# A change to a kernel

A Trainium2 kernel in Tile for eight cores. Each change is traced through the code before it is run; then its result is given, and at the end why.

## The inputs

From the reference program:

~~~python
D_MODEL = 1024
BATCH = 1
SEQ = 512
DEPTH = 2
DIFF_HEADS = 4
DIFF_HEAD_DIM = 64
DIFF_WIDTH = DIFF_HEADS * 2 * DIFF_HEAD_DIM
SB_HEADS = 8
SB_HEAD_DIM = 64
SB_WIDTH = SB_HEADS * SB_HEAD_DIM
IN_COLS = 3 * DIFF_WIDTH + 3 * SB_WIDTH + 2 * D_MODEL
FFN_HIDDEN = -(-(8 * D_MODEL) // (3 * 256)) * 256
Q_BLOCK = 128
ROPE_THETA = 10000.0
NORM_EPS = 1e-6
kernel_name = "hybrid_diffattn_stickbreaking_gated"
_drawn_inputs = setup_float32
def setup_float32(seed: int = 0) -> dict:
    key = jax.random.key(0)
    ks = jax.random.split(key, 14)
    f32 = jnp.float32
    nrm = lambda k, shape, scale: jax.random.normal(k, shape, f32) * scale
    return {
        "x": nrm(ks[0], (BATCH, SEQ, D_MODEL), 1.0),
        "norm_attn": 1.0 + nrm(ks[1], (DEPTH, D_MODEL), 0.02),
        "w_in": nrm(ks[2], (DEPTH, D_MODEL, IN_COLS), D_MODEL ** -0.5),
        "b_gate": nrm(ks[3], (DEPTH, 2 * D_MODEL), 0.02),
        "diff_lambda": nrm(ks[4], (DEPTH, 4, DIFF_HEAD_DIM), 0.1),
        "diff_subln": 1.0 + nrm(ks[5], (DEPTH, 2 * DIFF_HEAD_DIM), 0.02),
        "w_o_diff": nrm(ks[6], (DEPTH, DIFF_WIDTH, D_MODEL), DIFF_WIDTH ** -0.5),
        "w_o_sb": nrm(ks[7], (DEPTH, SB_WIDTH, D_MODEL), SB_WIDTH ** -0.5),
        "w_out": nrm(ks[8], (DEPTH, D_MODEL, D_MODEL), D_MODEL ** -0.5),
        "norm_ffn": 1.0 + nrm(ks[9], (DEPTH, D_MODEL), 0.02),
        "w_ffn_in": nrm(ks[10], (DEPTH, D_MODEL, 2 * FFN_HIDDEN), D_MODEL ** -0.5),
        "w_ffn_out": nrm(ks[11], (DEPTH, FFN_HIDDEN, D_MODEL), FFN_HIDDEN ** -0.5),
        "norm_final": 1.0 + nrm(ks[12], (D_MODEL,), 0.02),
    }
def setup_float32(seed=0):
    import zlib
    import numpy as np
    out = dict(_drawn_inputs(seed))
    spreads = {}
    factors = {'b_gate': 8.0, 'diff_subln': 4.787, 'norm_ffn': 2.958, 'norm_final': 2.889}
    for name, (base, spread) in spreads.items():
        noise = np.random.default_rng([zlib.crc32(name.encode()), seed]).standard_normal(out[name].shape)
        drawn = base * np.exp(spread * noise) if base else spread * noise
        out[name] = __import__('jax').numpy.asarray(drawn.astype(out[name].dtype))
    for name, factor in factors.items():
        out[name] = (out[name] * factor).astype(out[name].dtype)
    return out
def setup_inputs():
    return {k: jnp.asarray(v).astype(jnp.bfloat16) for k, v in setup_float32(0).items()}
~~~

## The kernel

This version passes the check below.

~~~python
import math
import ml_dtypes
import numpy as np
import concourse.bass as bass
from concourse import mybir
BF = mybir.dt.bfloat16
F32 = mybir.dt.float32
F16 = mybir.dt.float16
ALU = mybir.AluOpType
ACT = mybir.ActivationFunctionType
AX = mybir.AxisListType
P = 128
S = 512
D = 1024
T = 64
HID = 352
EPS = 1e-6
NEG = -1.0e30
KT = ((0, 128), (128, 128), (256, 96))
LE, SP, SL = "natural_log_exp_and_others", "softplus", "silu_and_others"
def input_shard_spec():
    ax = ("core_a", "core_b", "hbm")
    return {"x": (None, ax, None), "w_ffn_out": (None, ax, None)}
def _constants():
    r = np.arange(P)
    ident = np.eye(P)
    mq = np.where(r[None, :] > r[:, None], NEG, 0.0)
    mk = np.where(r[:, None] > r[None, :], NEG, 0.0)
    mks = np.where(r[:, None] >= r[None, :], NEG, 0.0)
    nu = np.where(r[:, None] >= r[None, :], -1.0, 0.0)
    rot = np.zeros((P, P))
    for b in (0, 64):
        for m in range(32):
            rot[b + m + 32, b + m] = -1.0
            rot[b + m, b + m + 32] = 1.0
    return np.concatenate([ident, mq, mk, mks, nu, rot], 1).astype(ml_dtypes.bfloat16)
def _rope():
    inv = 10000.0 ** (-np.arange(0, 64, 2, dtype=np.float64) / 64.0)
    ang = np.arange(S)[None, :] * inv[np.arange(P) % 32][:, None]
    return np.stack([np.cos(ang), np.sin(ang)], 1).astype(np.float16)
def _parity():
    t = np.zeros((8, P, 2), np.float32)
    for c in range(8):
        t[c, :, c % 2] = 1.0
    return t
def kernel(tc, ins, outs):
    nc = tc.nc
    out = outs[0]
    pid = nc.sync.partition_id()
    consts = _constants()
    c_id = nc.inline_tensor(np.ascontiguousarray(consts[:, 0:P]), name="c_id")
    c_const = nc.inline_tensor(np.ascontiguousarray(consts[:, P:]), name="c_const")
    c_rope = nc.inline_tensor(_rope(), name="c_rope")
    c_par = nc.inline_tensor(_parity(), name="c_par")
    NOSYNC = mybir.DependencyInfo(mybir.DependencyClass.NoSync, mybir.DependencyReason.DATA)
    SYNC = mybir.DependencyInfo(mybir.DependencyClass.Sync, mybir.DependencyReason.DATA)
    with (
        tc.sbuf_pool(name="cst", bufs=1) as cst,
        tc.sbuf_pool(name="wts", bufs=1) as wts,
        tc.sbuf_pool(name="rcv", bufs=1) as rcv,
        tc.sbuf_pool(name="act", bufs=1) as act,
        tc.sbuf_pool(name="tmp", bufs=1) as tmp,
        tc.psum_pool(name="ps", bufs=8) as psp,
    ):
        def bank(name, dtype=F32):
            return psp.tile([P, 512 if dtype == F32 else 1024], dtype, name=name, tag="bank")
        def table(name):
            nc.scalar.preload_act_table_set(name)
        lut = nc.scalar.activation
        pe = nc.tensor.matmul
        def pm(out_, lhsT, rhs, start=False):
            pe(out_, lhsT, rhs, start=start, stop=True, skip_group_check=True)
        order = tc.manual_schedule(engines={mybir.EngineType.PE, mybir.EngineType.Activation, mybir.EngineType.DVE})
        def flat(ap):
            return ap.rearrange("p a b -> p (a b)")
        x_tok = cst.tile([T, D], BF, name="x_tok")
        nc.sync.dma_start(out=x_tok[:], in_=ins["x"][0])
        ident_t = cst.tile([P, P], BF, name="ident_t")
        nc.scalar.dma_start(out=ident_t[:], in_=c_id[:])
        rows_a = cst.tile([16, P], BF, name="rows_a")
        nc.scalar.dma_start(out=rows_a[:], in_=ins["norm_attn"].rearrange("l (k p) -> (l k) p", p=P))
        table(LE)
        IDENT = ident_t[:]
        cc_t = cst.tile([P, 5, P], BF, name="cc_t")
        MQ, MK, MKS, NU, ROT = (cc_t[:, i, :] for i in range(5))
        fill_t = cst.tile([P, 4, P], BF, name="fill_t")
        ONES, MEAN, NONES, MDV = (fill_t[:, i, :] for i in range(4))
        warm = cst.tile([P, S], BF, name="warm")
        nc.vector.memset(warm[:], 0.0)
        for t_, v_ in ((MEAN, 1.0 / D), (ONES, 1.0), (NONES, -1.0), (MDV, 1.0 / P)):
            nc.vector.memset(t_, v_)
        epsc = cst.tile([P, 1], F32, name="epsc")
        onec = cst.tile([P, 1], F32, name="onec")
        onef = cst.tile([1, P], F32, name="onef")
        kzs = act.tile([P, S], BF, name="kzs")
        kzd = act.tile([P, S], BF, name="kzd")
        nc.vector.memset(epsc[:], EPS)
        nc.vector.memset(onec[:], 1.0)
        nc.vector.memset(onef[:], 1.0)
        nc.vector.memset(kzs[64:128, :], 0.0)
        nc.vector.memset(kzd[64:128, :], 0.0)
        vd = act.tile([P, 4, 129], BF, name="vd")
        nc.vector.memset(vd[:, :, 128:129], 1.0)
        def warm_up(n):
            ps = bank("warm_ps")
            for _ in range(n):
                pm(ps[:], IDENT, warm[:], True)
        chain = []
        def bulk(dst, src, after=None, depth=4):
            d = nc.sync.dma_start(out=dst, in_=src)
            if after is not None:
                tc.add_manual_dep(d.ins, after.ins.name, SYNC, reason="load order")
            if len(chain) >= depth:
                tc.add_manual_dep(d.ins, chain[-depth].ins.name, SYNC, reason="load order")
            chain.append(d)
            return d
        def win_views(l):
            src = ins["w_in"][l].rearrange("(k p) c -> p k c", p=P)
            return src, src.rearrange("p k (b c) -> p k b c", b=10)
        def load_win_qk(l, after=None, depth=4):
            w = wts.tile([P, 8, 448], BF, name="win")
            src, v10 = win_views(l)
            for d, b in ((128, 3), (192, 4), (0, 0), (64, 1)):
                bulk(w[:, :, d:d + 64], v10[:, :, b, bass.ds(pid * 64, 64)], after, depth)
            return w
        def load_win_v(l, w, after=None):
            src, v10 = win_views(l)
            for h in range(2):
                bulk(w[:, 4 * h:4 * h + 4, 256:384], v10[:, 4 * h:4 * h + 4, 2, bass.ds((pid // 2) * 128, 128)], after)
            bulk(w[:, :, 384:448], v10[:, :, 5, bass.ds(pid * 64, 64)])
        def load_win_g(l):
            src, v10 = win_views(l)
            g = wts.tile([P, 8, 256], BF, name="wing")
            for h in range(2):
                bulk(g[:, 4 * h:4 * h + 4, :], src[:, 4 * h:4 * h + 4, bass.ds(3072 + pid * 256, 256)])
            return g
        def small(dst, src):
            d = nc.sync.dma_start(out=dst, in_=src)
            tc.add_manual_dep(d.ins, chain[-1].ins.name, NOSYNC, reason="load order")
        def load_mat(nm, l, tag, n, after=None):
            t = wts.tile([P, n, D], BF, name=tag)
            v = ins[nm][l].rearrange("(k p) c -> p k c", p=P)
            for h in range(n):
                bulk(t[:, h, :], v[:, h, :], after)
            return t
        def load_ffn(l, after=None):
            a = wts.tile([P, 8, 2, HID], BF, name="wfi")
            v = ins["w_ffn_in"][l].rearrange("(k p) (b c) -> p k b c", p=P, b=2)
            for h in range(4):
                for b in range(2):
                    bulk(a[:, 2 * h:2 * h + 2, b, :], v[:, 2 * h:2 * h + 2, b, bass.ds(pid * HID, HID)], after)
            b = wts.tile([P, 3, D], BF, name="wfo")
            w = ins["w_ffn_out"][l]
            for t, (c0, cn) in enumerate(KT):
                bulk(b[0:cn, t, :], w[c0:c0 + cn, :])
            return a, b
        W = [dict(), dict()]
        W[0]["in"] = load_win_qk(0, None, 8)
        hr = [[rcv.tile([P, 2, 8, T], BF, name=f"hr{i}_{q}") for q in range(4)] for i in range(2)] * 2
        rr = [rcv.tile([P, 8, T], F32, name=f"rr{i}") for i in range(4)]
        rs = [[rcv.tile([P, 8, 2, T], BF, name=f"rs_{q}") for q in range(4)]] * 2
        gr = [[rcv.tile([P, 8, T], BF, name=f"gr{l}_{g}") for g in range(2)] for l in range(2)]
        osr = [rcv.tile([P, 8, T], BF, name=f"osr{l}") for l in range(2)]
        odr = [rcv.tile([P, 8, T], BF, name=f"odr{l}") for l in range(2)]
        yr = [rcv.tile([T, 8, 256], BF, name=f"yr{q}") for q in range(4)]
        shared = [t[:] for g in hr[0:2] + rs[0:1] + gr for t in g] + [t[:] for t in rr + osr + odr + yr]
        with tc.collective(replica_groups=[list(range(8))], shared_outs=shared, sems=40) as cc, order:
            sem_i = [0]
            def exchange(dst, src, **kw):
                s = cc.sems[sem_i[0]]
                sem_i[0] += 1
                inc = cc.remote_dma_broadcast_einops(dst, src, remote_sem=s, **kw)
                cc.wait_inc(s, inc, acquire=[dst])
            def to_tokens(dst, src):
                exchange(dst, src[:].rearrange("p (s f) -> p s f", s=8), rearrange="R p S f -> S p R f")
            class Gather:
                def __init__(self, i, gcol):
                    self.i, self.g = i, gcol
                    self.h = tmp.tile([P, 8, T], BF, name="h", bufs=2)
                    self.sq = tmp.tile([P, 8, T], BF, name="sq")
                def send(self, q):
                    exchange(hr[self.i][q][:], self.h[:, 2 * q:2 * q + 2, :], repeat="R p c f -> S p c R f")
                def square(self, x, j0, n):
                    lut(self.sq[:, j0:j0 + n, :], x[:, j0:j0 + n, :], ACT.Square)
                def stats(self, j0, n):
                    if j0 == 0:
                        self.ps = bank("nrm")
                    for j in range(j0, j0 + n):
                        pm(self.ps[:, 0:T], MEAN, self.sq[:, j, :], j == 0)
                def finish(self):
                    t_ = tmp.tile([P, T], F32, name="lnr")
                    r = tmp.tile([P, T], F32, name="rstd")
                    lut(t_[:], self.ps[:, 0:T], ACT.Ln, bias=epsc[:])
                    i_ = lut(r[:], t_[:], ACT.Exp, scale=-0.5)
                    exchange(rr[self.i][:], r[:], repeat="R p f -> S p R f")
                    return i_
            def gain(x, gcol, nm):
                g = tmp.tile([P, 8, T], F32, name=nm)
                nc.gpsimd.tensor_tensor(g[:], x[:], gcol.unsqueeze(2).broadcast_to([P, 8, T]), ALU.mult)
                return g
            cols = cst.tile([P, 42], F32, name="cols")
            pc = bank("pcol", BF)
            xt = act.tile([P, 8, T], F32, name="xt0")
            xp = bank("xp", BF)
            for j in range(8):
                nc.tensor.transpose(xp[:, j * T:(j + 1) * T], x_tok[:, j * P:(j + 1) * P], IDENT[0:T, 0:T])
            nc.tensor.transpose(pc[:, 0:16], rows_a[:], IDENT[0:16, 0:16])
            nc.vector.tensor_copy(cols[:, 0:16], pc[:, 0:16])
            G = Gather(0, cols[:, 0:8])
            for q in range(4):
                last_h = nc.vector.tensor_tensor(G.h[:, 2 * q:2 * q + 2, :], xp[:, 2 * q * T:(2 * q + 2) * T].rearrange("p (a b) -> p a b", a=2), cols[:, 2 * q:2 * q + 2].unsqueeze(2).broadcast_to([P, 2, T]), ALU.mult)
                G.send(q)
            lut(flat(G.sq[:]), xp[:, 0:512], ACT.Square)
            warm_up(3)
            G.stats(0, 8)
            nc.vector.tensor_copy(flat(xt[:]), xp[:, 0:512])
            got = G.finish()
            warm_up(2)
            d = nc.sync.dma_start(out=flat(cc_t[:]), in_=c_const[:])
            tc.add_manual_dep(d.ins, last_h.ins.name, SYNC, reason="load order")
            rope = cst.tile([P, 2, S], F16, name="rope")
            rows_b = cst.tile([26, P], BF, name="rows_b")
            lamr = cst.tile([1, 2, 4, 64], BF, name="lamr")
            par = cst.tile([P, 2], F32, name="par")
            rows2 = cst.tile([4, P], BF, name="rows2")
            load_win_v(0, W[0]["in"], got)
            bulk(rope[:], c_rope[:])
            small(par[:], c_par[bass.ds(pid, 1)].rearrange("o p c -> (o p) c"))
            W[0]["g"] = load_win_g(0)
            small(rows_b[0:16, :], ins["norm_ffn"].rearrange("l (k p) -> (l k) p", p=P))
            small(rows_b[16:24, :], ins["norm_final"].rearrange("(k p) -> k p", p=P))
            small(rows_b[24:26, :], ins["diff_subln"][:, :])
            for l in range(2):
                small(rows2[2 * l:2 * l + 2, :], ins["b_gate"][l, bass.ds(pid * 256, 256)].rearrange("(b p) -> b p", p=P))
            small(lamr[:], ins["diff_lambda"][:, :, :].unsqueeze(0))
            W[0]["os"] = load_mat("w_o_sb", 0, "wos", 4)
            W[0]["od"] = load_mat("w_o_diff", 0, "wod", 4)
            W[0]["out"] = load_mat("w_out", 0, "wout", 8)
            W[0]["ffn"] = load_ffn(0)
            class Proj:
                def __init__(self, l):
                    self.l = l
                    self.sb, self.df = bank("ps_sb"), bank("ps_df")
                def piece(self, q):
                    w = W[self.l]["in"]
                    for k in (2 * q, 2 * q + 1):
                        mv = hr[2 * self.l][q][:, k % 2]
                        pe(self.sb[:], w[:, k, 128:256], mv, start=k == 0, stop=k == 7)
                        pe(self.df[:], w[:, k, 0:128], mv, start=k == 0, stop=k == 7)
            subln = cst.tile([P, 2], F32, name="subln")
            nbias = cst.tile([P, 4], F32, name="nbias")
            lamc = cst.tile([P, 2], F32, name="lamc")
            sums = cst.tile([1, 4], F32, name="sums")
            esum = cst.tile([1, 4], F32, name="esum")
            nlam = cst.tile([1, 2], F32, name="nlam")
            lam_init = [0.8 - 0.6 * math.exp(-0.3 * l) for l in range(2)]
            def parameters(step):
                if step == 0:
                    pcb = bank("pcolb", BF)
                    nc.tensor.transpose(pcb[:, 0:26], rows_b[:], IDENT[0:26, 0:26])
                    nc.tensor.transpose(pcb[:, 32:36], rows2[:], IDENT[0:4, 0:4])
                    nc.vector.tensor_copy(cols[:, 16:42], pcb[:, 0:26])
                    nc.vector.tensor_scalar(nbias[:], pcb[:, 32:36], -1.0, None, ALU.mult)
                    for l in range(2):
                        nc.vector.tensor_scalar(subln[:, l:l + 1], cols[:, 40 + l:41 + l], 1.0 - lam_init[l], None, ALU.mult)
                    prod = cst.tile([1, 2, 2, 64], F32, name="prod")
                    nc.vector.tensor_tensor(prod[:], lamr[:, :, 0::2, :], lamr[:, :, 1::2, :], ALU.mult)
                    nc.vector.tensor_reduce(sums[:], prod[:].rearrange("o l a d -> o (l a) d"), AX.X, ALU.add)
                    lut(esum[:], sums[:], ACT.Exp)
                else:
                    for l in range(2):
                        nc.vector.scalar_tensor_tensor(nlam[:, l:l + 1], esum[:, 2 * l + 1:2 * l + 2], -lam_init[l], esum[:, 2 * l:2 * l + 1], ALU.add, ALU.subtract)
                    lp = bank("lamp")
                    pe(lp[:, 0:2], onef[:], nlam[:], start=True, stop=True)
                    nc.vector.tensor_copy(lamc[:], lp[:, 0:2])
            table(SP)
            pj = Proj(0)
            for q in range(4):
                pj.piece(q)
            for l in range(2):
                w = W[l]["in"]
                hq = hr[2 * l]
                ra = flat(rr[2 * l][:])
                vs = tmp.tile([P, 4, 2, 64], BF, name="vs")
                rtok = tmp.tile([P, 4], F32, name="rtok")
                rpar = tmp.tile([P, 4, 2], F32, name="rpar")
                def v_mm(h):
                    ps = bank(f"v{h}")
                    for u in range(2):
                        t = 2 * h + u
                        for k in range(8):
                            pm(ps[:, u * 192:u * 192 + 192], flat(hq[k // 2][:, k % 2, 2 * t:2 * t + 2, :]), w[:, k, 256:448], u == 0 and k == 0)
                    return ps
                def v_out(h, ps):
                    v3 = ps[:, 0:384].rearrange("p (t c) -> p t c", t=2)
                    t = slice(2 * h, 2 * h + 2)
                    nc.vector.tensor_tensor(vs[:, t], v3[:, :, 128:192].unsqueeze(2).broadcast_to([P, 2, 2, 64]), rpar[:, t].unsqueeze(3).broadcast_to([P, 2, 2, 64]), ALU.mult)
                    nc.vector.tensor_tensor(vd[:, t, 0:128], v3[:, :, 0:128], rtok[:, t].unsqueeze(2).broadcast_to([P, 2, P]), ALU.mult)
                qs = tmp.tile([P, S], BF, name="qs")
                got = nc.vector.tensor_tensor(qs[:], pj.sb[:], ra, ALU.mult)
                nc.vector.tensor_scalar(kzs[0:64, :], qs[64:128, :], 0.125, None, ALU.mult)
                qk = tmp.tile([P, S], BF, name="qk")
                nc.vector.tensor_tensor(qk[:], pj.df[:], ra, ALU.mult)
                if l == 1:
                    W[1]["od"] = load_mat("w_o_diff", 1, "wod", 4, got)
                    W[1]["out"] = load_mat("w_out", 1, "wout", 8)
                    W[1]["ffn"] = load_ffn(1)
                if l == 1:
                    va = v_mm(0)
                rdiag = tmp.tile([P, 4, P], F32, name="rdiag")
                nc.gpsimd.tensor_tensor(rdiag[:], ra.rearrange("p (a b) -> p a b", a=4), IDENT.unsqueeze(1).broadcast_to([P, 4, P]), ALU.mult)
                zb = [bank("z0"), bank("z1"), bank("z2")]
                z = [zb[0][:, 0:512], zb[1][:, 0:384], zb[2][:, 0:256], zb[2][:, 256:384]]
                sp = []
                def z_mm(j):
                    n = S - P * j
                    pm(z[j], kzs[:, P * j:P * j + P], qs[:, P * j:S], j < 3)
                    pm(z[j][:, 0:P], IDENT, MKS)
                def z_sp(j):
                    s_ = tmp.tile([P, S - P * j], BF, name=f"sp{j}")
                    lut(s_[:], z[j], ACT.Softplus)
                    sp.append(s_)
                z_mm(0)
                z_sp(0)
                z_mm(1)
                z_sp(1)
                ps_rot = bank("ps_rot")
                pe(ps_rot[:], ROT, qk[:], start=True, stop=True)
                z_mm(2)
                z_mm(3)
                z_sp(2)
                z_sp(3)
                table(LE)
                t1 = tmp.tile([P, S], BF, name="t1")
                nc.vector.tensor_tensor(t1[:], qk[:], rope[:, 0, :], ALU.mult)
                t2 = tmp.tile([P, S], BF, name="t2")
                nc.vector.tensor_tensor(t2[:], ps_rot[:], rope[:, 1, :], ALU.mult)
                dq = tmp.tile([P, S], BF, name="dq")
                nc.vector.tensor_tensor(dq[:], t1[:], t2[:], ALU.add)
                nc.vector.tensor_copy(kzd[0:64, :], dq[64:128, :])
                if l == 0:
                    va = v_mm(0)
                nc.vector.tensor_reduce(rtok[:], rdiag[:], AX.X, ALU.add)
                nc.gpsimd.tensor_tensor(rpar[:], rtok[:].unsqueeze(2).broadcast_to([P, 4, 2]), par[:].unsqueeze(1).broadcast_to([P, 4, 2]), ALU.mult)
                vb = v_mm(1)
                v_out(0, va)
                sb_ = [bank("s0"), bank("s1"), bank("s3")]
                s = [sb_[0][:, 384:512], sb_[1][:, 0:256], sb_[0][:, 0:384], sb_[2][:, 0:512]]
                mx = tmp.tile([P, 4], F32, name="mx")
                dg = [tmp.tile([P, P], BF, name=f"dg{i}") for i in range(4)]
                for i in (3, 2, 0, 1):
                    n = P * (i + 1)
                    pm(s[i], dq[:, P * i:P * i + P], kzd[:, 0:n], i > 0)
                    pm(s[i][:, P * i:n], IDENT, MQ)
                for i in (3, 2, 1, 0):
                    nc.vector.reduce_max(mx[:, i:i + 1], s[i], AX.X)
                    nc.gpsimd.tensor_scalar(dg[i][:], IDENT, mx[:, i:i + 1], -1.0, ALU.mult, ALU.mult)
                v_out(1, vb)
                at = []
                for j in range(4):
                    n = S - P * j
                    pm(z[j], NU, sp[j][:])
                    for i in range(j + 1, 4):
                        pm(z[j][:, P * (i - j):n], NONES, sp[i][:])
                    if j == 2:
                        continue
                    for i in ((2, 3) if j == 3 else (j,)):
                        a_ = tmp.tile([P, S - P * i], BF, name=f"at{i}")
                        lut(a_[:], z[i], ACT.Exp)
                        at.append(a_)
                stb = [bank("st0"), bank("st1"), bank("st2")]
                st = [stb[0][:, 0:512], stb[1][:, 0:384], stb[2][:, 0:256], stb[1][:, 384:512]]
                pt = [None] * 4
                def st_mm(j):
                    n = S - P * j
                    pm(st[j], kzd[:, P * j:P * j + P], dq[:, P * j:S], j < 3)
                    pm(st[j][:, 0:P], IDENT, MK)
                def st_max(j):
                    for i in range(j, 4):
                        pm(st[j][:, P * (i - j):P * (i - j + 1)], ONES, dg[i][:])
                def st_exp(j):
                    pt[j] = tmp.tile([P, S - P * j], BF, name=f"pt{j}")
                    lut(pt[j][:], st[j], ACT.Exp, scale=0.125)
                for j in (1, 3, 2, 0):
                    st_mm(j)
                st_max(2)
                st_exp(2)
                st_max(3)
                st_max(1)
                st_exp(3)
                st_exp(1)
                st_max(0)
                st_exp(0)
                po = bank("po_sb")
                for j in range(4):
                    pm(po[:, P * j:S], flat(vs[:, j]), at[j][:], j == 0)
                if l == 0:
                    parameters(0)
                osb = tmp.tile([P, S], BF, name="osb")
                nc.vector.tensor_copy(osb[:], po[:])
                to_tokens(osr[l][:], osb)
                wg = W[l]["g"]
                gps = {}
                gp = [tmp.tile([P, S], F32, name=f"gp{g}") for g in range(2)]
                gt = [tmp.tile([P, S], BF, name=f"gt{g}") for g in range(2)]
                def gate_mm(g, u):
                    gps[g, u] = bank(f"g{g}{u}")
                    for k in range(8):
                        pe(gps[g, u][:, 0:256], wg[:, k, 128 * g:128 * g + 128], hq[k // 2][:, k % 2, 4 * u:4 * u + 4, :].rearrange("p a b -> p (a b)"), start=k == 0, stop=k == 7)
                def gate_ev(g, u):
                    c = slice(256 * u, 256 * u + 256)
                    nc.vector.tensor_tensor(gp[g][:, c], gps[g, u][:, 0:256], ra[:, c], ALU.mult)
                def gate_act(g):
                    cs = [slice(256 * u, 256 * u + 256) for u in range(2)]
                    for c in cs:
                        lut(gp[g][:, c], gp[g][:, c], ACT.Exp, bias=nbias[:, 2 * l + g:2 * l + g + 1], scale=-1.0)
                    for c in cs:
                        lut(gp[g][:, c], gp[g][:, c], ACT.Ln, bias=onec[:])
                    for c in cs:
                        lut(gt[g][:, c], gp[g][:, c], ACT.Exp, scale=-1.0)
                    to_tokens(gr[l][g][:], gt[g])
                gate_mm(0, 0)
                pob = [bank("po_d0"), bank("po_d1")]
                for j in (2, 3, 1, 0):
                    for i in range(3, j - 1, -1):
                        pm(pob[i // 2][:, (i % 2) * 129:(i % 2) * 129 + 129], pt[j][:, P * (i - j):P * (i - j + 1)], vd[:, j, :], (i, j) in ((3, 2), (1, 1)))
                rl = tmp.tile([P, 4], F32, name="rl")
                ot = tmp.tile([P, 4, P], BF, name="ot")
                def o_norm(h, act_engine):
                    nc.vector.reciprocal(rl[:, 2 * h:2 * h + 2], pob[h][:, 128:258:129])
                    for u in range(2):
                        i = 2 * h + u
                        if act_engine:
                            nc.scalar.mul(ot[:, i, :], pob[h][:, u * 129:u * 129 + 128], rl[:, i:i + 1])
                        else:
                            nc.vector.tensor_scalar(ot[:, i, :], pob[h][:, u * 129:u * 129 + 128], rl[:, i:i + 1], None, ALU.mult)
                o_norm(1, True)
                o_norm(0, False)
                od = tmp.tile([P, S], BF, name="od")
                gate_ev(0, 0)
                gate_mm(0, 1)
                pot = [bank("pot0", BF), bank("pot1", BF)]
                for i in (2, 3, 0, 1):
                    nc.tensor.transpose(pot[i // 2][:, (i % 2) * P:(i % 2 + 1) * P], ot[:, i, :], IDENT)
                nc.scalar.copy(od[:, 256:512], pot[1][:, 0:256])
                nc.vector.tensor_copy(od[:, 0:256], pot[0][:, 0:256])
                to_tokens(odr[l][:], od)
                gate_ev(0, 1)
                gate_act(0)
                xtg = gain(xt, cols[:, 16 + 8 * l:24 + 8 * l], "xtg")
                gate_mm(1, 0)
                if l == 0:
                    parameters(1)
                ob = tmp.tile([P, 4, T], BF, name="ob")
                nc.vector.tensor_tensor(ob[:], osr[l][:, 0::2, :], osr[l][:, 1::2, :], ALU.add)
                gate_mm(1, 1)
                gate_ev(1, 0)
                dd = tmp.tile([P, 4 * T], BF, name="dd")
                nc.vector.scalar_tensor_tensor(dd[:].rearrange("p (a b) -> p a b", a=4), odr[l][:, 1::2, :], lamc[:, l:l + 1], odr[l][:, 0::2, :], ALU.mult, ALU.add)
                dsq = tmp.tile([P, 4 * T], BF, name="dsq")
                nc.vector.tensor_tensor(dsq[:], dd[:], dd[:], ALU.mult)
                psq = bank("psq")
                pe(psq[:, 0:4 * T], MDV, dsq[:], start=True, stop=True)
                gate_ev(1, 1)
                lnd = tmp.tile([P, 4 * T], F32, name="lnd")
                dr = tmp.tile([P, 4 * T], F32, name="dr")
                lut(lnd[:], psq[:, 0:4 * T], ACT.Ln, bias=epsc[:])
                lut(dr[:], lnd[:], ACT.Exp, scale=-0.5)
                gate_act(1)
                wos, wod, wout = W[l]["os"], W[l]["od"], W[l]["out"]
                pso = bank("pso")
                for j in range(8):
                    for k in range(4):
                        pm(pso[:, j * T:(j + 1) * T], wos[:, k, j * P:(j + 1) * P], ob[:, k, :], j == 0 and k == 0)
                dn = tmp.tile([P, 4 * T], BF, name="dn")
                nc.vector.scalar_tensor_tensor(dn[:], dd[:], subln[:, l:l + 1], dr[:], ALU.mult, ALU.mult)
                psd = bank("psd")
                for j in range(8):
                    for k in range(4):
                        pm(psd[:, j * T:(j + 1) * T], wod[:, k, j * P:(j + 1) * P], dn[:, k * T:(k + 1) * T], j == 0 and k == 0)
                m1 = tmp.tile([P, 8, T], F32, name="m1")
                m2 = tmp.tile([P, 8, T], F32, name="m2")
                m = tmp.tile([P, 8, T], BF, name="m")
                for g in range(2):
                    nc.vector.tensor_tensor(m1[:, g::2, :], pso[:].rearrange("p (a b) -> p a b", a=8)[:, g::2, :], gr[l][g][:, 4:8, :], ALU.mult)
                    nc.vector.tensor_tensor(m2[:, g::2, :], psd[:].rearrange("p (a b) -> p a b", a=8)[:, g::2, :], gr[l][g][:, 0:4, :], ALU.mult)
                    nc.vector.tensor_tensor(m[:, g::2, :], m1[:, g::2, :], m2[:, g::2, :], ALU.add)
                psx = [bank(f"psx{q}") for q in range(4)]
                x1 = act.tile([P, 8, T], F32, name=f"x1_{l}")
                G = Gather(2 * l + 1, cols[:, 16 + 8 * l:24 + 8 * l])
                for q in range(4):
                    for j in (2 * q, 2 * q + 1):
                        for k in (0, 2, 4, 6, 1, 3, 5, 7):
                            pm(psx[q][:, (j % 2) * T:(j % 2 + 1) * T], wout[:, k, j * P:(j + 1) * P], m[:, k, :], j % 2 == 0 and k == 0)
                    for j in (2 * q, 2 * q + 1):
                        last_h = nc.vector.scalar_tensor_tensor(G.h[:, j, :], psx[q][:, (j % 2) * T:(j % 2 + 1) * T], cols[:, 16 + 8 * l + j:17 + 8 * l + j], xtg[:, j, :], ALU.mult, ALU.add)
                    G.send(q)
                for q in range(4):
                    nc.vector.tensor_tensor(flat(x1[:, 2 * q:2 * q + 2, :]), psx[q][:, 0:2 * T], flat(xt[:, 2 * q:2 * q + 2, :]), ALU.add)
                    if q % 2:
                        G.square(x1, 2 * q - 2, 4)
                gcol = cols[:, 8:16] if l == 0 else cols[:, 32:40]
                x1g = gain(x1, gcol, "x1g")
                wfi, wfo = W[l]["ffn"]
                fq = hr[2 * l + 1]
                raf = flat(rr[2 * l + 1][:])
                am = tmp.tile([P, 3, S], BF, name="am")
                pg = [bank(f"fg{t}") for t in range(3)]
                pu = [bank(f"fu{t}") for t in range(3)]
                def f_mm(t, k):
                    c0, cn = KT[t]
                    mv = fq[k // 2][:, k % 2]
                    a_ = pe(pg[t][0:cn, :], wfi[:, k, 0, c0:c0 + cn], mv, start=k == 0, stop=k == 7)
                    pe(pu[t][0:cn, :], wfi[:, k, 1, c0:c0 + cn], mv, start=k == 0, stop=k == 7)
                    return a_
                def f_act(t):
                    c0, cn = KT[t]
                    gg = tmp.tile([P, S], F32, name="gg", bufs=2)
                    nc.vector.tensor_tensor(gg[0:cn, :], pg[t][0:cn, :], raf[0:cn, :], ALU.mult)
                    sg = tmp.tile([P, S], BF, name="sg", bufs=2)
                    lut(sg[0:cn, :], gg[0:cn, :], ACT.Silu)
                    uu = tmp.tile([P, S], BF, name="uu", bufs=2)
                    nc.vector.tensor_tensor(uu[0:cn, :], pu[t][0:cn, :], raf[0:cn, :], ALU.mult)
                    nc.vector.tensor_tensor(am[0:cn, t, :], sg[0:cn, :], uu[0:cn, :], ALU.mult)
                f_mm(0, 0)
                f_mm(0, 1)
                f_mm(0, 2)
                G.stats(0, 8)
                G.finish()
                table(SL)
                for t in range(3):
                    for k in range(3 if t == 0 else 0, 8):
                        i_ = f_mm(t, k)
                        if l == 0 and t == 0 and k == 6:
                            W[1]["in"] = load_win_qk(1, i_)
                            load_win_v(1, W[1]["in"])
                            W[1]["g"] = load_win_g(1)
                            W[1]["os"] = load_mat("w_o_sb", 1, "wos", 4)
                    f_act(t)
                table(LE)
                x2 = act.tile([P, 8, T], F32, name=f"x2_{l}")
                if l == 0:
                    G = Gather(2, gcol)
                    yg = G.h
                else:
                    yg = tmp.tile([P, 8, T], BF, name="h", bufs=2)
                    ysq = tmp.tile([P, 8, T], BF, name="sq")
                def fo_mm(j, ps, ts):
                    for t in ts:
                        c0, cn = KT[t]
                        pe(ps[:], wfo[0:cn, t, j * P:(j + 1) * P], am[0:cn, t, :], start=t == 0, stop=t == 2)
                def rs_mm(q):
                    ps = bank(f"rs{q}")
                    for r in range(8):
                        pe(ps[:, 0:P], IDENT, flat(rs[l][q][:, r]), start=r == 0, stop=r == 7)
                    return ps
                def rs_out(q, ps):
                    for j in (2 * q, 2 * q + 1):
                        nc.vector.scalar_tensor_tensor(yg[:, j, :], ps[:, (j % 2) * T:(j % 2 + 1) * T], gcol[:, j:j + 1], x1g[:, j, :], ALU.mult, ALU.add)
                    if l == 0:
                        G.send(q)
                    nc.vector.tensor_tensor(flat(x2[:, 2 * q:2 * q + 2, :]), ps[:, 0:P], flat(x1[:, 2 * q:2 * q + 2, :]), ALU.add)
                    if l == 0:
                        G.square(x2, 2 * q, 2)
                    else:
                        lut(ysq[:, 2 * q:2 * q + 2, :], x2[:, 2 * q:2 * q + 2, :], ACT.Square)
                pf = [None] * 8
                for j in range(4):
                    pf[j] = bank(f"fo{j}")
                    fo_mm(j, pf[j], (0, 1))
                def fo_pair(q):
                    fo = tmp.tile([P, 2, S], BF, name="fo", bufs=3)
                    for jj in range(2):
                        j = 2 * q + jj
                        if pf[j] is None:
                            pf[j] = bank(f"fo{j}")
                            fo_mm(j, pf[j], (0, 1, 2))
                        else:
                            fo_mm(j, pf[j], (2,))
                        if jj == 0:
                            nc.scalar.copy(fo[:, jj, :], pf[j][:])
                        else:
                            nc.vector.tensor_copy(fo[:, jj, :], pf[j][:])
                    exchange(rs[l][q][:], fo[:].rearrange("p c (s f) -> p c s f", s=8), rearrange="R p c S f -> S p R c f")
                fo_pair(0)
                fo_pair(1)
                fo_pair(2)
                r0 = rs_mm(0)
                rs_out(0, r0)
                fo_pair(3)
                r1 = rs_mm(1)
                rs_out(1, r1)
                if l == 0:
                    G.stats(0, 2)
                    r2 = rs_mm(2)
                    rs_out(2, r2)
                    G.stats(2, 2)
                    pj = Proj(1)
                    pj.piece(0)
                    r3 = rs_mm(3)
                    rs_out(3, r3)
                    G.stats(4, 2)
                    pj.piece(1)
                    G.stats(6, 2)
                    G.finish()
                    table(SP)
                    pj.piece(2)
                    pj.piece(3)
                else:
                    yt = bank("yt", BF)
                    psr = bank("psr")
                    def y_mm(q):
                        for j in (2 * q, 2 * q + 1):
                            nc.tensor.transpose(yt[0:T, j * P:(j + 1) * P], yg[:, j, :], IDENT)
                        for j in (2 * q, 2 * q + 1):
                            pm(psr[0:T, 0:1], ysq[:, j, :], MEAN[:, 0:1], j == 0)
                    r2 = rs_mm(2)
                    rs_out(2, r2)
                    y_mm(0)
                    y_mm(1)
                    r3 = rs_mm(3)
                    rs_out(3, r3)
                    y_mm(2)
                    y_mm(3)
                xt = x2
            rl = tmp.tile([T, 1], F32, name="rl")
            rt = tmp.tile([T, 1], F32, name="rt")
            lut(rl[:], psr[0:T, 0:1], ACT.Ln, bias=epsc[0:T, :])
            lut(rt[:], rl[:], ACT.Exp, scale=-0.5)
            ytok = act.tile([T, D], BF, name="ytok")
            for q in range(4):
                if q % 2:
                    nc.scalar.mul(ytok[:, q * 256:(q + 1) * 256], yt[0:T, q * 256:(q + 1) * 256], rt[:])
                else:
                    nc.vector.tensor_scalar(ytok[:, q * 256:(q + 1) * 256], yt[0:T, q * 256:(q + 1) * 256], rt[:], None, ALU.mult)
                exchange(yr[q][:], ytok[:, q * 256:(q + 1) * 256], repeat="R p f -> S p R f")
                nc.sync.dma_start(out=out[0].rearrange("(r p) d -> p r d", p=T)[:, :, q * 256:(q + 1) * 256], in_=yr[q][:])
~~~

## The check

Each version is built for the chip and then run in the instruction-level simulator with its race detector on. The run must end, and the outputs must be finite and agree with the reference within bounds. A version can fail by a data race, a semaphore race, a deadlock, NaN or inf, wrong values, a read of memory that it has not written, or a refusal by the build. The simulator fills memory that was never written with NaN and refuses most reads of bytes that still belong to an earlier tile. Tile gives a tile its slot at its first write; tiles of one tag take their slots in the order in which the code first writes them, while other ready work may be reordered; a deadlock over slots is found when the kernel is built.

## Change 1, to the kernel above

~~~diff
--- before.py
+++ after.py
@@ -70,7 +70,7 @@
         pe = nc.tensor.matmul
         def pm(out_, lhsT, rhs, start=False):
             pe(out_, lhsT, rhs, start=start, stop=True, skip_group_check=True)
-        order = tc.manual_schedule(engines={mybir.EngineType.PE, mybir.EngineType.Activation, mybir.EngineType.DVE})
+        order = tc.manual_schedule(engines={mybir.EngineType.PE, mybir.EngineType.Activation, mybir.EngineType.DVE, mybir.EngineType.Pool})
         def flat(ap):
             return ap.rearrange("p a b -> p (a b)")
         x_tok = cst.tile([T, D], BF, name="x_tok")
@@ -284,15 +284,15 @@
                 vs = tmp.tile([P, 4, 2, 64], BF, name="vs")
                 rtok = tmp.tile([P, 4], F32, name="rtok")
                 rpar = tmp.tile([P, 4, 2], F32, name="rpar")
-                def v_mm(h):
-                    ps = bank(f"v{h}")
-                    for u in range(2):
-                        t = 2 * h + u
-                        for k in range(8):
-                            pm(ps[:, u * 192:u * 192 + 192], flat(hq[k // 2][:, k % 2, 2 * t:2 * t + 2, :]), w[:, k, 256:448], u == 0 and k == 0)
-                    return ps
-                def v_out(h, ps):
-                    v3 = ps[:, 0:384].rearrange("p (t c) -> p t c", t=2)
+                vb = {}
+                def v_mm(t):
+                    h, u = t // 2, t % 2
+                    if u == 0:
+                        vb[h] = bank(f"v{h}")
+                    for k in range(8):
+                        pm(vb[h][:, u * 192:u * 192 + 192], flat(hq[k // 2][:, k % 2, 2 * t:2 * t + 2, :]), w[:, k, 256:448], u == 0 and k == 0)
+                def v_out(h):
+                    v3 = vb[h][:, 0:384].rearrange("p (t c) -> p t c", t=2)
                     t = slice(2 * h, 2 * h + 2)
                     nc.vector.tensor_tensor(vs[:, t], v3[:, :, 128:192].unsqueeze(2).broadcast_to([P, 2, 2, 64]), rpar[:, t].unsqueeze(3).broadcast_to([P, 2, 2, 64]), ALU.mult)
                     nc.vector.tensor_tensor(vd[:, t, 0:128], v3[:, :, 0:128], rtok[:, t].unsqueeze(2).broadcast_to([P, 2, P]), ALU.mult)
@@ -306,7 +306,7 @@
                     W[1]["out"] = load_mat("w_out", 1, "wout", 8)
                     W[1]["ffn"] = load_ffn(1)
                 if l == 1:
-                    va = v_mm(0)
+                    v_mm(0)
                 rdiag = tmp.tile([P, 4, P], F32, name="rdiag")
                 nc.gpsimd.tensor_tensor(rdiag[:], ra.rearrange("p (a b) -> p a b", a=4), IDENT.unsqueeze(1).broadcast_to([P, 4, P]), ALU.mult)
                 zb = [bank("z0"), bank("z1"), bank("z2")]
@@ -331,6 +331,8 @@
                 z_sp(2)
                 z_sp(3)
                 table(LE)
+                nc.vector.tensor_reduce(rtok[:], rdiag[:], AX.X, ALU.add)
+                nc.gpsimd.tensor_tensor(rpar[:], rtok[:].unsqueeze(2).broadcast_to([P, 4, 2]), par[:].unsqueeze(1).broadcast_to([P, 4, 2]), ALU.mult)
                 t1 = tmp.tile([P, S], BF, name="t1")
                 nc.vector.tensor_tensor(t1[:], qk[:], rope[:, 0, :], ALU.mult)
                 t2 = tmp.tile([P, S], BF, name="t2")
@@ -339,35 +341,44 @@
                 nc.vector.tensor_tensor(dq[:], t1[:], t2[:], ALU.add)
                 nc.vector.tensor_copy(kzd[0:64, :], dq[64:128, :])
                 if l == 0:
-                    va = v_mm(0)
-                nc.vector.tensor_reduce(rtok[:], rdiag[:], AX.X, ALU.add)
-                nc.gpsimd.tensor_tensor(rpar[:], rtok[:].unsqueeze(2).broadcast_to([P, 4, 2]), par[:].unsqueeze(1).broadcast_to([P, 4, 2]), ALU.mult)
-                vb = v_mm(1)
-                v_out(0, va)
+                    v_mm(0)
+                v_mm(1)
+                v_mm(2)
+                v_out(0)
                 sb_ = [bank("s0"), bank("s1"), bank("s3")]
                 s = [sb_[0][:, 384:512], sb_[1][:, 0:256], sb_[0][:, 0:384], sb_[2][:, 0:512]]
                 mx = tmp.tile([P, 4], F32, name="mx")
                 dg = [tmp.tile([P, P], BF, name=f"dg{i}") for i in range(4)]
-                for i in (3, 2, 0, 1):
+                def s_mm(i):
                     n = P * (i + 1)
                     pm(s[i], dq[:, P * i:P * i + P], kzd[:, 0:n], i > 0)
                     pm(s[i][:, P * i:n], IDENT, MQ)
-                for i in (3, 2, 1, 0):
-                    nc.vector.reduce_max(mx[:, i:i + 1], s[i], AX.X)
-                    nc.gpsimd.tensor_scalar(dg[i][:], IDENT, mx[:, i:i + 1], -1.0, ALU.mult, ALU.mult)
-                v_out(1, vb)
-                at = []
-                for j in range(4):
+                def u_mm(j):
                     n = S - P * j
                     pm(z[j], NU, sp[j][:])
                     for i in range(j + 1, 4):
                         pm(z[j][:, P * (i - j):n], NONES, sp[i][:])
-                    if j == 2:
-                        continue
-                    for i in ((2, 3) if j == 3 else (j,)):
-                        a_ = tmp.tile([P, S - P * i], BF, name=f"at{i}")
-                        lut(a_[:], z[i], ACT.Exp)
-                        at.append(a_)
+                at = []
+                def u_exp(j):
+                    a_ = tmp.tile([P, S - P * j], BF, name=f"at{j}")
+                    lut(a_[:], z[j], ACT.Exp)
+                    at.append(a_)
+                for i in (3, 2, 0):
+                    s_mm(i)
+                u_mm(0)
+                u_exp(0)
+                s_mm(1)
+                u_mm(1)
+                u_exp(1)
+                u_mm(2)
+                u_mm(3)
+                u_exp(2)
+                u_exp(3)
+                for i in (3, 2, 1, 0):
+                    nc.vector.reduce_max(mx[:, i:i + 1], s[i], AX.X)
+                    (nc.gpsimd if i else nc.vector).tensor_scalar(dg[i][:], IDENT, mx[:, i:i + 1], -1.0, ALU.mult, ALU.mult)
+                v_mm(3)
+                v_out(1)
                 stb = [bank("st0"), bank("st1"), bank("st2")]
                 st = [stb[0][:, 0:512], stb[1][:, 0:384], stb[2][:, 0:256], stb[1][:, 384:512]]
                 pt = [None] * 4
@@ -396,6 +407,7 @@
                     pm(po[:, P * j:S], flat(vs[:, j]), at[j][:], j == 0)
                 if l == 0:
                     parameters(0)
+                xtg = gain(xt, cols[:, 16 + 8 * l:24 + 8 * l], "xtg")
                 osb = tmp.tile([P, S], BF, name="osb")
                 nc.vector.tensor_copy(osb[:], po[:])
                 to_tokens(osr[l][:], osb)
@@ -410,10 +422,10 @@
                 def gate_ev(g, u):
                     c = slice(256 * u, 256 * u + 256)
                     nc.vector.tensor_tensor(gp[g][:, c], gps[g, u][:, 0:256], ra[:, c], ALU.mult)
-                def gate_act(g):
-                    cs = [slice(256 * u, 256 * u + 256) for u in range(2)]
-                    for c in cs:
-                        lut(gp[g][:, c], gp[g][:, c], ACT.Exp, bias=nbias[:, 2 * l + g:2 * l + g + 1], scale=-1.0)
+                cs = [slice(256 * u, 256 * u + 256) for u in range(2)]
+                def gate_exp(g, u):
+                    lut(gp[g][:, cs[u]], gp[g][:, cs[u]], ACT.Exp, bias=nbias[:, 2 * l + g:2 * l + g + 1], scale=-1.0)
+                def gate_out(g):
                     for c in cs:
                         lut(gp[g][:, c], gp[g][:, c], ACT.Ln, bias=onec[:])
                     for c in cs:
@@ -446,8 +458,9 @@
                 nc.vector.tensor_copy(od[:, 0:256], pot[0][:, 0:256])
                 to_tokens(odr[l][:], od)
                 gate_ev(0, 1)
-                gate_act(0)
-                xtg = gain(xt, cols[:, 16 + 8 * l:24 + 8 * l], "xtg")
+                gate_exp(0, 0)
+                gate_exp(0, 1)
+                gate_out(0)
                 gate_mm(1, 0)
                 if l == 0:
                     parameters(1)
@@ -464,9 +477,11 @@
                 gate_ev(1, 1)
                 lnd = tmp.tile([P, 4 * T], F32, name="lnd")
                 dr = tmp.tile([P, 4 * T], F32, name="dr")
+                gate_exp(1, 0)
                 lut(lnd[:], psq[:, 0:4 * T], ACT.Ln, bias=epsc[:])
+                gate_exp(1, 1)
                 lut(dr[:], lnd[:], ACT.Exp, scale=-0.5)
-                gate_act(1)
+                gate_out(1)
                 wos, wod, wout = W[l]["os"], W[l]["od"], W[l]["out"]
                 pso = bank("pso")
                 for j in range(8):
@@ -488,9 +503,12 @@
                 psx = [bank(f"psx{q}") for q in range(4)]
                 x1 = act.tile([P, 8, T], F32, name=f"x1_{l}")
                 G = Gather(2 * l + 1, cols[:, 16 + 8 * l:24 + 8 * l])
+                warm_up(2)
                 for q in range(4):
-                    for j in (2 * q, 2 * q + 1):
-                        for k in (0, 2, 4, 6, 1, 3, 5, 7):
+                    for k in (0, 2, 4, 6, 1, 3, 5, 7):
+                        if q == 0 and k == 1:
+                            warm_up(2)
+                        for j in (2 * q, 2 * q + 1):
                             pm(psx[q][:, (j % 2) * T:(j % 2 + 1) * T], wout[:, k, j * P:(j + 1) * P], m[:, k, :], j % 2 == 0 and k == 0)
                     for j in (2 * q, 2 * q + 1):
                         last_h = nc.vector.scalar_tensor_tensor(G.h[:, j, :], psx[q][:, (j % 2) * T:(j % 2 + 1) * T], cols[:, 16 + 8 * l + j:17 + 8 * l + j], xtg[:, j, :], ALU.mult, ALU.add)
@@ -500,7 +518,6 @@
                     if q % 2:
                         G.square(x1, 2 * q - 2, 4)
                 gcol = cols[:, 8:16] if l == 0 else cols[:, 32:40]
-                x1g = gain(x1, gcol, "x1g")
                 wfi, wfo = W[l]["ffn"]
                 fq = hr[2 * l + 1]
                 raf = flat(rr[2 * l + 1][:])
@@ -527,6 +544,7 @@
                 f_mm(0, 2)
                 G.stats(0, 8)
                 G.finish()
+                x1g = gain(x1, gcol, "x1g")
                 table(SL)
                 for t in range(3):
                     for k in range(3 if t == 0 else 0, 8):
~~~

### Trace

1. Hunks in order.
 - `manual_schedule` gains `EngineType.Pool`: Pool instructions now keep code order.
 - `v_mm(h)` becomes `v_mm(t)`, one token tile per call; bank handles sit in dict `vb`; `v_out(h)` reads `vb[h]`.
 - `l == 1` early call: now only t=0, half of bank v0.
 - `rtok` and `rpar` move ahead of `t1`.
 - Calls become `v_mm(0)` (l=0), `v_mm(1)`, `v_mm(2)`, `v_out(0)`; the s and z matmuls are interleaved; dg0 goes to VectorE; `v_mm(3)` and `v_out(1)` follow.
 - `xtg` moves up to just after `parameters(0)`.
 - `gate_act` splits into `gate_exp` and `gate_out`; the layer's two uses are reordered around `lnd`.
 - `warm_up(2)` appears twice around psx; the psx loop becomes k outer, j inner.
 - `x1g` moves below `G.finish()`.

2. Names. `vb = {}` is rebuilt each layer before any `v_mm`. The old results `va` and `vb = v_mm(1)` are gone and no line still uses them. `v_mm` is called with 0, 1, 2, 3 once each in both layers: l=1 calls 0 early, l=0 later, and the shared lines call 1, 2, 3. `cs` is set before `gate_exp` and `gate_out` run. `at` is appended in order 0, 1, 2, 3 by `u_exp`, as `at[j]` expects.

3. Are the halves of a v bank correct with other matmuls between them? t=0 runs `u == 0 and k == 0` as start, clearing the bits of the 2 KiB bank, and fills columns 0:192. t=1 has no start: its columns 192:384 have clear bits, so k=0 overwrites and k=1..7 add. In l=1 the z and rotation matmuls run between, but they write other tiles, hence other banks while v0 lives. t=2 and t=3 do the same in v1, with s and u matmuls between. The start-clears-one-bank rule in the Trainium skill's PSUM page makes this sound. `v_out(0)` is coded after t=0 and t=1; `v_out(1)` after t=3, so no column is read unwritten.

4. s matmuls: order 3, 2, 0, then 1. s3 owns its bank with start. s2 starts bank s0 over columns 0:384. s[0] uses columns 384:512 of the same bank without start, after s2, so it overwrites clear bits; its mask then adds. s[1] starts bank s1. Same order inside each bank as before.

5. u matmuls: `z[j]` is accumulated without start. z0 holds its logits from `z_mm(0)`; j=0 adds NU and three NONES products, then `u_exp(0)`. For the shared bank zb[2], could ACT read z[2] while PE writes z[3]? `u_mm(2)` and `u_mm(3)` both precede `u_exp(2)` in code, and Tile serializes two engines on the same bank of one tensor. That closes it.

6. PSUM slots: can eight run out? Layer 0 first writes run ps_sb, ps_df, z0, z1, ps_rot, z2, v0, v1: eight. s3 and s0 take the slots of ps_sb and ps_df, freed by the `qs` and `qk` reads, earlier on VectorE. s1 takes another, ps_rot (freed by `t2`) or v0 (freed by `v_out(0)`), both earlier in code. Live then: z0, z1, z2, v1, s3, s0, s1, seven. Layer 1 only moves v0 ahead of z0, with the same peak. st1, st2, st0 need three: v0 or rot, then z0 after `u_exp(0)`, and others after `u_exp(1)` or `reduce_max`, all coded earlier. No release lies behind its waiter in program order.

7. dg0 on VectorE: `IDENT` bf16 input, an fp32 [P,1] pointer scalar, and immediate -1.0; one tensor input, all starting at partition 0, SBUF output. Legal. It reads mx[:,0:1] just written by the preceding `reduce_max` on the same engine. The VectorE page of the Trainium skill says such a read is stale without a wait, but Tile tracks the RAW and emits the semaphore. `st_max(0)` reads dg[0] after it is written. Pool reads columns 1 to 3 of mx, disjoint from column 0.

8. `rtok` earlier: it reads `rdiag`, written by Pool before the z matmuls in code. `rpar` follows on Pool and reads `rtok` and `par`. Both precede `v_out(0)`. GpSimd touches no PSUM: mx, IDENT, rtok, xt and x1 are SBUF.

9. Pool in code order: can it form a cycle? Its visible work is rdiag, rpar, dg3, dg2, dg1, xtg, x1g. Each operand is produced earlier in code: xtg needs cols 16:32, written in `parameters(0)` one line above for l=0, and xt from xt0 or x2. x1g needs x1, complete before `G.stats`. Which engine carries the exchanges is hidden inside `cc`. If it is Pool, sends and waits also follow code order, and every core runs the same order. A send's source is always written earlier in code, so no wait needs a later instruction; x1g behind `G.finish()`'s exchange only starts later. Code order alone gives no cycle.

10. Single-buffer tags: the second xtg write (l=1) comes after the last l=0 read in the `G.h` loop. x1g for l=1 is after l=0 `rs_out(3)`. `rtok` and `rpar` in l=1 follow all l=0 `v_out`. No tag gains a reader behind its next writer, and no new SBUF tag appears.

11. Gates: `gate_exp(1, 0)` needs `gate_ev(1, 0)`, coded earlier; `gate_exp(1, 1)` follows `gate_ev(1, 1)`. `gate_out(1)` runs Ln and Exp over both halves afterwards, then sends gt[1]. nbias is ready from `parameters(0)`. The in-place chain per column is unchanged.

12. psx with k outer: q=0, k=0: j=0 starts the bank into columns 0:64, then j=1 overwrites columns 64:128 with clear bits. k=2, 4, 6, 1, 3, 5, 7 add to both. Start is not repeated, since j=1 fails `j % 2 == 0`. q=3 runs j=6, 7 alike. The warm matmuls in between write a separate tile with start, in another bank. Live tiles: pso, psd, two warm tiles, up to four psx: eight at worst, and the warm tiles need no reader, so they free themselves. `IDENT` and `warm` were written at the start.

13. Received buffers: hr0 is rewritten by Gather 2. A peer's last reads are its PE `v_mm` and `gate_mm`; `v_mm(3)` still precedes `gate_mm`, the fo matmuls and the rs send that every core awaits before `G.send`. MATMULs complete in program order, so the chain covers the moved read too. rs and fq accesses keep their places.

14. Weighing: no certain fault appears. The riskiest new access is the v bank held half-filled across other matmuls; the single start at `u == 0 and k == 0` and `v_out(1)` after `v_mm(3)` close it. The remaining doubt is Pool's forced order next to exchange instructions not shown. The forecast is a pass.

Verdict before the run: it passes the check (chance of passing: 87 in 100).

### Result

The version passed the check.

## Why change 1 passed

A near version read memory that it had not written, or went out of bounds:

~~~text
concourse.bass_interp.WorkerFailure: Worker process crashed during simulation: 1 (exit code 1), 2 (exit code 1), 3 (exit code 1), 4 (exit code 1), 5 (exit code 1), 6 (exit code 1), 7 (exit code 1), 8 (exit code 1)
Worker 1 raised RuntimeError: Attempt to read data for sbuf tensor cols_179 (id: 47) accessed memory that's uninitialized
(The other workers' errors are in this exception's `raised`, and on stderr.)
~~~

From that version to this one:

~~~diff
--- before.py
+++ after.py
@@ -380,5 +380,4 @@
                 v_mm(3)
                 v_out(1)
-                xtg = gain(xt, cols[:, 16 + 8 * l:24 + 8 * l], "xtg")
                 stb = [bank("st0"), bank("st1"), bank("st2")]
                 st = [stb[0][:, 0:512], stb[1][:, 0:384], stb[2][:, 0:256], stb[1][:, 384:512]]
@@ -409,4 +408,5 @@
                 if l == 0:
                     parameters(0)
+                xtg = gain(xt, cols[:, 16 + 8 * l:24 + 8 * l], "xtg")
                 osb = tmp.tile([P, S], BF, name="osb")
                 nc.vector.tensor_copy(osb[:], po[:])
~~~

The easiest break is the moved `xtg = gain(xt, cols[:, 16 + 8 * l:24 + 8 * l], "xtg")`. At `l` = 0 it reads columns 16 to 23 of `cols`. Until then only columns 0 to 15 are written, by `nc.vector.tensor_copy(cols[:, 0:16], pc[:, 0:16])`. The rest come from `nc.vector.tensor_copy(cols[:, 16:42], pcb[:, 0:26])`, inside `parameters(0)`.

Tile takes dependencies from code order. A read coded before the write therefore gets no edge that makes it wait for that write. The near version placed `gain` straight after `v_out(1)`, ahead of `parameters(0)`. Its workers stopped on `cols` being "uninitialized". The message names the tensor but not the instruction; the reader is this `gain`: it is the only line on which the two versions differ, and every other read of columns 16 and up stands below the copy in `parameters(0)`.

Here `gain` stands just below `parameters(0)`, so the read waits for the VectorE copy. At `l` = 1 columns 24 to 31 are long written. The kernel before the change was protected in the same way: its `gain` came after `gate_act(0)`, also below `parameters(0)`.

The deciding rule, write before read in code order, comes from the code and the check's rule on unwritten memory. What a chip would return for the near version is not run.

The trace in hindsight. The forecast was right. Step 9 decided it: "cols 16:32, written in `parameters(0)` one line above for l=0" is the exact line that the near version lacked above its read. It was used there for a deadlock question, and step 14 named the half-filled v bank as the riskiest access instead. No step on which the verdict rests proved false. Step 1 overstates one hunk: only gate 1's calls are reordered around `lnd`, while gate 0's `gate_exp(0, 0)`, `gate_exp(0, 1)` and `gate_out(0)` keep the order of the old `gate_act(0)`. Step 9 left open which engine carries the exchanges "hidden inside `cc`"; by default `cc.wait_inc` executes nothing and holds no engine, and the pass settles that Pool's code order made no deadlock in the build or the simulator.

To carry over. When an instruction moves earlier, check for each operand slice in the first loop trip which line writes those columns and that it stands above the new place; here part of `cols` is filled only under `if l == 0:`.
